# A change to a kernel

A Trainium2 kernel in Tile. Each change is traced through the code before it is run; then its result is given, and at the end why.

## The inputs

From the reference program:

~~~python
D_MODEL = 1024
BATCH = 1
SEQ = 256
DEPTH = 1
CHUNK = 64
Q_BLOCK = 128
ATT_WIDTH = D_MODEL // 2
ATT_HEAD_DIM = 64
ATT_HEADS = ATT_WIDTH // (2 * ATT_HEAD_DIM)
LRU_WIDTH = D_MODEL - ATT_WIDTH
LRU_BLOCKS = 8
LRU_BLOCK_DIM = LRU_WIDTH // LRU_BLOCKS
LRU_C = 8.0
CONV_WIDTH = 4
IN_COLS = 3 * ATT_WIDTH + 2 * LRU_WIDTH
N_EXPERTS = 32
TOP_K = 4
D_EXPERT = D_MODEL
SWIGLU_LIMIT = 7.0
SWIGLU_ALPHA = 1.702
EXPERT_BLOCK = 256
ALPHA = (2.0 * DEPTH) ** 0.25
BETA = (8.0 * DEPTH) ** -0.25
LN_EPS = 1e-5
SUBLN_EPS = 1e-5
kernel_name = "hybrid_diffattn_rglru_moe_deepnorm"
~~~

The reference program's inputs, by name, type and shape:

~~~text
x: float32 [1, 256, 1024]
ln0_g: float32 [1024]
ln0_b: float32 [1024]
w_in: float32 [1, 1024, 2560]
conv_w: float32 [1, 4, 512]
conv_b: float32 [1, 512]
w_rg_a: float32 [1, 8, 64, 64]
b_rg_a: float32 [1, 8, 64]
w_rg_x: float32 [1, 8, 64, 64]
b_rg_x: float32 [1, 8, 64]
lru_lambda: float32 [1, 512]
lam_q1: float32 [1, 64]
lam_k1: float32 [1, 64]
lam_q2: float32 [1, 64]
lam_k2: float32 [1, 64]
subln_g: float32 [1, 128]
w_out: float32 [1, 1024, 1024]
ln1_g: float32 [1, 1024]
ln1_b: float32 [1, 1024]
w_router: float32 [1, 1024, 32]
b_router: float32 [1, 32]
w_gu: float32 [1, 32, 1024, 2048]
b_gu: float32 [1, 32, 2048]
w_down: float32 [1, 32, 1024, 1024]
b_down: float32 [1, 32, 1024]
ln2_g: float32 [1, 1024]
ln2_b: float32 [1, 1024]
~~~

## The kernel

This version passes the check below. Parts that the changes do not touch are left out, as marked.

~~~python
import math
from contextlib import ExitStack
import concourse.bass as bass
import concourse.tile as tile
from concourse import mybir
from concourse._compat import with_exitstack
from concourse.masks import make_identity
F32 = mybir.dt.float32
F32R = mybir.dt.float32r
I32 = mybir.dt.int32
AF = mybir.ActivationFunctionType
OP = mybir.AluOpType
AX = mybir.AxisListType
ENG = mybir.EngineType
P = 128
D = 1024
T = 256
NT = T // P
KT = D // P
H = 4
NE = 32
CAP = 64
OCAP = 32
NX = 15
FIXED = 4
WIDE = 12
ALPHA = 2.0 ** 0.25
EPS = 1e-5
LAM_INIT = 0.8 - 0.6 * math.exp(-0.0)
BIG = 1e30
BIGGEST = 3.4028234663852886e38
NW1 = 6
LATE = 21
NPRE = 4
SLOTS = (0, 0, 0, 0, 2, 1, 0, 4, 0, 5)
NH = 6
NU = 4
FIN = (10, 12)
WARM = 9
SB = 4
LOP = ((0, 2, 3), (1, 3), (1, 3), (0, 1, 3), (0, 1, 2, 3), (0, 2), (1,))
RING = 1024
TKW = dict(schedule_with_timeline_sim=True)
GROUPS = [[e, e + 1] for e in range(0, NE, 2)]
@with_exitstack
def trunk(ctx, tc, x, ln0_g, ln0_b, w_in, conv_w, conv_b, w_rg_a, b_rg_a, w_rg_x, b_rg_x,
          lru_lambda, lam_q1, lam_k1, lam_q2, lam_k2, subln_g, w_out, ln1_g, ln1_b,
          w_router, b_router, w_gu, b_gu, w_down, b_down, ln2_g, ln2_b, out):
    nc = tc.nc
    ctx.enter_context(tc.manual_schedule(engines={ENG.PE, ENG.SP}))
    V, A, PE, G, SP = nc.vector, nc.scalar, nc.tensor, nc.gpsimd, nc.sync
    PSUM = bass.MemoryType.PSUM
    keep = ctx.enter_context(tc.tile_pool(name="keep", bufs=1))
    wpool = ctx.enter_context(tc.tile_pool(name="wpool", bufs=NW1, reuse_waits="tile"))
    sb, sa, sr = ExitStack(), ExitStack(), ExitStack()
    pb = sb.enter_context(tc.tile_pool(name="pb", bufs=1, side="right"))
    pr = sr.enter_context(tc.tile_pool(name="pr", bufs=1, side="right"))
    pa = sa.enter_context(tc.tile_pool(name="pa", bufs=1))
    s1p, s2p = ExitStack(), ExitStack()
    psp = s1p.enter_context(tc.tile_pool(name="psp", bufs=4, space=PSUM, side="right"))
    pss = s2p.enter_context(tc.tile_pool(name="pss", bufs=2, space=PSUM))
    wpool2 = []
    def f32(ap):
        return ap.bitcast(F32)
    def ps1(name):
        return psp.tile([P, 512], F32, tag="ps", name=name)
    def ps2(name):
        return pss.tile([P, 2, 512], F32, tag="sc", name=name)
    acc = [keep.tile([P, D], F32, name=f"acc{t}") for t in range(NT)]
    def kunit(t, name, shape=(P, D)):
        return keep.tile(list(shape), F32, tag=f"K{t}", name=name)
    def unit(tag, name, shape=(P, 4, T), dtype=F32):
        return pa.tile(list(shape), dtype, tag=tag, name=name)
    def wtile(name, pool=0):
        return (wpool, *wpool2)[pool].tile([P, 4096], F32, tag=f"w{pool}", name=name)
    def load_in(c, parts=1, between=()):
        src = w_in[0][:, c * 512:(c + 1) * 512].rearrange("(j p) n -> p j n", p=P)
        ws = []
        ww = wtile(f"win{c}").rearrange("p (h j n) -> p h j n", h=2, j=4)
        for h in range(2):
            w = ww[:, h]
            n = 4 // parts
            for i in range(0, 4, n):
                SP.dma_start(w[:, i:i + n], src[:, 4 * h + i:4 * h + i + n])
            ws.append(w)
            for dst, src_s in between if h == 0 else ():
                SP.dma_start(dst, src_s)
        return ws
    def load_out(c):
        ws = []
        ww = wtile(f"wout{c}").rearrange("p (h j n) -> p h j n", h=2, j=2)
        for h in range(2):
            w = ww[:, h]
            o = c * 512 + h * 256
            SP.dma_start(w, w_out[0][o:o + 256, :].rearrange("(j p) n -> p j n", p=P))
            ws.append(w)
        return ws
    def in_pair(c, jp):
        return win[c][jp // 2][:, 2 * (jp % 2):2 * (jp % 2) + 2]
    tmps = [pa.tile([P, 2, T], F32, tag="s", bufs=SB, name=f"xn{k2}") for k2 in range(SB)]
    wg = unit("W", "wg", (P, 2, 4, P))
    kT = unit("U1", "kT")
    qT = unit("U3", "qT")
    xo = unit("xo", "xo", (P, KT, T), F32R)
    lnb = [unit("A", "g0b", (P, D)), unit("B", "b0b", (P, D))]
    xc = unit("U4", "xc")
    xl = unit("U2", "xl", (P, 4, T + 3))
    distm = pa.tile([P, 384], F32, name="distm")
    lamt = pa.tile([1, 6, 64], F32, tag="s", bufs=SB, name="lamt")
    lamr, lam2 = lamt[:, 0:4], lamt[:, 4:6]
    rows_d = pa.tile([16, P], F32, tag="rows", name="rows_d")
    rows_c = pa.tile([32, P], F32, tag="rows", name="rows_c")
    rows_1 = keep.tile([16, P], F32, name="rows_1")
    row_s = pa.tile([1, P], F32, name="row_s")
    xf = x.rearrange("b (t p) d -> p (b t) d", p=P)
    xt = [kunit(t, f"x{t}") for t in range(NT)]
    for t in range(NT):
        for n in range(2):
            SP.dma_start(xt[t][:, n * 512:(n + 1) * 512], xf[:, t, n * 512:(n + 1) * 512])
    for i, r in enumerate((ln0_g, ln0_b)):
        SP.dma_start(rows_d[8 * i:8 * i + 8, :], r.rearrange("(k c) -> k c", c=P))
    win, wout = {}, {}
    win[0] = load_in(0, 2)
    lams4 = [(lamr[:, i, :], l) for i, l in enumerate((lam_q1, lam_k1, lam_q2, lam_k2))]
    win[1] = load_in(1)
    for dst, src in ((rows_c[0:16, :], conv_w[0].rearrange("w (b c) -> (w b) c", c=P)),
                     (rows_c[16:20, :], conv_b.rearrange("o (b c) -> (o b) c", c=P)),
                     (rows_c[20:24, :], b_rg_a[0].rearrange("(b two) d -> b (two d)", two=2)),
                     (rows_c[24:28, :], b_rg_x[0].rearrange("(b two) d -> b (two d)", two=2)),
                     (rows_c[28:32, :], lru_lambda.rearrange("o (b c) -> (o b) c", c=P))):
        SP.dma_start(dst, src)
    G.memset(wg, 0.0)
    wgs = [(wg[g * 64:(g + 1) * 64, i, :, g * 64:(g + 1) * 64],
            w[0].rearrange("(b two) c d -> two c b d", two=2)[g])
           for i, w in enumerate((w_rg_a, w_rg_x)) for g in range(2)]
    win[3] = load_in(3, between=lams4 + wgs)
    for i, r in enumerate((ln1_g, ln1_b)):
        SP.dma_start(rows_1[8 * i:8 * i + 8, :], r[0].rearrange("(k c) -> k c", c=P))
    SP.dma_start(row_s, subln_g)
    win[2] = load_in(2)
    win[4] = load_in(4)
    wout[0] = load_out(0)
    wr = pb.tile([P, KT, NE], F32, name="wr")
    SP.dma_start(wr.rearrange("p (d j) e -> p d (j e)", j=2), w_router[0].rearrange("(d p j) e -> p d (j e)", p=P, j=2))
    br = pb.tile([1, NE], F32, name="br")
    SP.dma_start(br, b_router)
    bgu = pa.tile([P, 2, 512], F32, tag="atto", name="bgu")
    bgs = [keep.tile([P, 512], F32R, name=f"bgu{i}") for i in range(2)]
    for b in range(2):
        for i in range(4):
            q = 2 * (i % 2) + b
            SP.dma_start(bgu[i * 32:(i + 1) * 32, b], b_gu[0][:, q * 512:(q + 1) * 512])
    wout[1] = load_out(1)
    nchunk = [0]
    W = {}
# ... lines 156 to 158 left out
    def by_register(ex):
        return (w_gu[0][bass.ds(ex, 1)].rearrange("o (d p j) n -> p (o d) (j n)", p=P, j=2),
                w_down[0][bass.ds(ex, 1)].rearrange("o (g b p j) n -> p (o g) b (j n)", g=2, p=P, j=2))
    rows = {}
    def rows_of(e):
        if e not in rows:
            if e < FIXED:
                rows[e] = (w_gu[0, e].rearrange("(d p j) n -> p d (j n)", p=P, j=2),
                           w_down[0, e].rearrange("(g b p j) n -> p g b (j n)", g=2, p=P, j=2))
            else:
                rows[e] = by_register(nc.values_load(who[0][0:1, e:e + 1], engines=[ENG.SP], min_val=0, max_val=NE - 1))
        return rows[e]
    who = []
    def load_chunk():
# ... lines 173 to 177 left out
        if h < NU:
            SP.dma_start(w, gu[:, h])
            for j in range(2):
                W[e, 2 * h + j] = w[:, j * 2 * D:(j + 1) * 2 * D]
            return
        for g in range(2):
            s = down[:, g, h - NU]
            c = KT + 2 * (h - NU) + g
            W[e, c] = w[:, g * 2 * D:(g + 1) * 2 * D]
            for q in (slice(0, D), slice(D, 2 * D)) if (i, g) == (len(seq) - 1, 1) else (slice(0, 2 * D),):
                SP.dma_start(W[e, c][:, q], s[:, q])
    def w_dn(e, m, j, c0, n):
        return W[e, KT + m % 2 * 2 + m // 2][:, j * D + c0:j * D + c0 + n]
    for _ in range(NPRE):
        load_chunk()
    ident = keep.tile([P, P], F32, name="ident")
    make_identity(nc, ident)
    warm = keep.tile([P, 1], F32, name="warm")
    eps_t = keep.tile([P, 1], F32, name="eps_t")
    V.memset(eps_t, EPS)
    zero_t = keep.tile([P, 1], F32, name="zero_t")
    V.memset(zero_t, 0.0)
    A.activation(warm, eps_t, AF.Sqrt)
    ones = keep.tile([P, P], F32, name="ones")
    G.memset(ones, 1.0)
# ... lines 203 to 206 left out
    before = pb.tile([P, P], F32, name="before")
# ... lines 208 to 210 left out
    iota2 = keep.tile([P, 2, CAP], F32, name="iota2")
# ... lines 212 to 214 left out
    def ln_var(st, name, pool):
        mv = pool.tile([P, 2], F32, tag="mv", bufs=2, name=f"mv_{name}")
        V.bn_aggr(mv, st)
        rs = pool.tile([P, 1], F32, tag="rs", bufs=2, name=f"rs_{name}")
        sq[name] = A.activation(rs, mv[:, 1:2], AF.Sqrt, bias=eps_t, scale=1.0)
        return mv, rs
    def ln_finish(st, name, pool):
        mv, rs = ln_var(st, name, pool)
        V.reciprocal(rs, rs)
        return mv, rs
    def split(hi, src, lo, eng=None, act=True):
        if act:
            A.activation(hi, src, AF.Copy)
        else:
            V.tensor_copy(hi, src)
        return (eng or V).tensor_sub(lo, src, f32(hi))
    def bcast_row(ps, rows, j, start=True, stop=True):
        PE.matmul(ps, ident[:16, j:j + 1].to_broadcast([16, P]), rows, start=start, stop=stop, skip_group_check=True)
    def pairs(ap):
        return ap.rearrange("p (d q j) -> p d j q", q=P, j=2)
    def small_transpose(dst, src, ps, rows):
        PE.matmul(ps[:, :rows], src, ident[:rows, :rows], start=True, stop=True)
        V.tensor_copy(dst, ps[:, :rows])
    def pieces(name):
        return [pr.tile([P, 1024], F32R, tag=tag, bufs=n, name=f"{tag}{name}") for tag, n in (("hi", 4), ("lo", 3))]
    halves = {}
    def f32hi(c, jp):
        halves[c, jp] = [t.rearrange("p (j n) -> p j n", j=2) for t in pieces(f"{c}_{jp}")]
        return halves[c, jp][0]
    def split_lo(c, jp):
        hi, lo = halves[c, jp]
        (G if jp in LOP[c] else V).tensor_sub(lo, in_pair(c, jp), f32(hi))
    def split_in(c):
        last = None
        for jp in range(4):
            hi, lo = [t.rearrange("p (j n) -> p j n", j=2) for t in pieces(f"{c}_{jp}")]
            i = split(hi, in_pair(c, jp), lo, G if jp in LOP[c] else V)
            halves[c, jp] = hi, lo
            if jp not in LOP[c]:
                last = i
        return last
    def split_out(c):
        for j in range(4):
            if (c, j) == (1, 3):
                hi = pr.tile([P, 1024], F32R, tag="hi", bufs=4, name="hio1_3")
                lo = keep.tile([P, D], F32R, tag="K1", name="loo1_3")
            else:
                hi, lo = pieces(f"o{c}_{j}")
            split(hi, wout[c][j // 2][:, j % 2], lo, G if j in LOP[5 + c] else V)
            halves[5 + c, j] = hi, lo
    lps = [ps2(f"lnb{i}") for i in range(2)]
    wps = [lps[1][:, i] for i in range(2)]
    def busy(n, ps=None):
        for i in range(n):
            PE.matmul(wps[0][:, :P] if ps is None else ps, ident, ident, start=True, stop=True)
    busy(WARM)
    gb = pa.tile([P, 2, KT], F32, name="gb")
    hold = pr.tile([P, 1024], F32R, tag="hi", bufs=4, name="hold")
    V.memset(f32(hold[:, 0:1]), 0.0)
    xh = pr.tile([P, KT, T], F32R, tag="xh", name="xh")
    pst = [psp.tile([P, 2, T], F32, tag="ps", name=f"xT{k2}") for k2 in range(4)]
    st0 = [pa.tile([P, 2, 6], F32, tag="st", bufs=2, name=f"st0_{t}") for t in range(NT)]
    def stats(t, h):
        V.bn_stats(st0[t][:, h], xt[t][:, h * 512:(h + 1) * 512])
    def rows_n(t, mv, rs):
        V.tensor_scalar(xt[t], xt[t], mv[:, 0:1], rs, op0=OP.subtract, op1=OP.mult)
        for k in range(KT):
            PE.transpose(pst[k // 2][:, k % 2, t * P:(t + 1) * P], xt[t][:, k * P:(k + 1) * P], ident)
    def lnb_rows(i, ks):
        for k in ks:
            bcast_row(lps[i][:, k // 4, k % 4 * P:(k % 4 + 1) * P], rows_d, i * KT + k, k % 4 == 0)
    def scaled(k2):
        tmp = tmps[k2]
        for j in range(2):
            k = 2 * k2 + j
            if k2 % 2 == 0:
                A.activation(tmp[:, j], pst[k2][:, j], AF.Identity, bias=gb[:, 1, k:k + 1], scale=gb[:, 0, k:k + 1])
            else:
                V.tensor_scalar(tmp[:, j], pst[k2][:, j], gb[:, 0, k:k + 1], gb[:, 1, k:k + 1],
                                op0=OP.mult, op1=OP.add)
        if k2 % 2 == 0:
            A.activation(xh[:, 2 * k2:2 * k2 + 2], tmp, AF.Copy)
        else:
            V.tensor_copy(xh[:, 2 * k2:2 * k2 + 2], tmp)
    def rest(k2):
        sl = slice(2 * k2, 2 * k2 + 2)
        return V.tensor_sub(xo[:, sl], tmps[k2], f32(xh[:, sl]))
    with tc.manual_schedule(engines={ENG.DVE, ENG.Activation}):
        stats(0, 0)
        stats(0, 1)
        mv0, rs0 = ln_var(st0[0], "ln0_0", pa)
        stats(1, 0)
        V.reciprocal(rs0, rs0)
        rows_n(0, mv0, rs0)
        stats(1, 1)
        mv1, rs1 = ln_var(st0[1], "ln0_1", pa)
        PE.matmul(wps[1][:, :16], rows_d, ident[:16, :16], start=True, stop=True)
        lnb_rows(0, range(4))
        A.activation(gb.rearrange("p r k -> p (r k)"), wps[1][:, :16], AF.Copy)
        A.activation(f32hi(0, 0), in_pair(0, 0), AF.Copy)
        V.reciprocal(rs1, rs1)
        rows_n(1, mv1, rs1)
        lnb_rows(0, range(4, 8))
        lnb_rows(1, range(8))
        split_lo(0, 0)
        A.activation(f32hi(0, 1), in_pair(0, 1), AF.Copy)
        scaled(1)
        scaled(0)
        rest(0)
        split_lo(0, 1)
        rest(1)
        A.activation(f32hi(0, 2), in_pair(0, 2), AF.Copy)
        split_lo(0, 2)
        scaled(3)
        scaled(2)
        rest(2)
        ln_xo = rest(3)
        ln_hi = A.activation(f32hi(0, 3), in_pair(0, 3), AF.Copy)
        split_lo(0, 3)
    def passes(c, jp, j, k, m):
        hi, lo = halves[c, jp]
        ms = slice(m * P, (m + 1) * P)
        return (hi[:, j, ms], xh[:, k]), (hi[:, j, ms], xo[:, k]), (lo[:, j, ms], xh[:, k])
    def proj(c, ps, ks, ms=(0, 1, 2, 3)):
        for k in ks:
            for m in ms:
                for i, (a, b) in enumerate(passes(c, k // 2, k % 2, k, m)):
                    PE.matmul(ps[m // 2][:, m % 2], a, b, start=k == 0 and m % 2 == 0 and i == 0,
                              stop=k == KT - 1 and i == 2, skip_group_check=True)
    def pj(c):
        return [psp.tile([P, 2, T], F32, tag="ps", name=f"pj{c}_{h}") for h in range(2)]
    with tc.issue_after(ln_hi.ins):
        for i in range(2):
            A.activation(lnb[i].rearrange("p (a b) -> p a b", a=2), lps[i], AF.Copy)
    ps = pj(0)
    proj(0, ps, range(KT))
    for h in range(2):
        A.activation(qT[:, 2 * h:2 * h + 2], ps[h], AF.Copy, scale=0.125)
    lo1 = split_in(1)
    ps = pj(1)
    proj(1, ps, range(KT))
    for h in range(2):
        A.activation(kT[:, 2 * h:2 * h + 2], ps[h], AF.Copy)
    with tc.issue_after(lo1.ins):
        for t in range(NT):
            for n in range(2):
                ns = slice(n * 512, (n + 1) * 512)
                V.tensor_mul(acc[t][:, ns], xt[t][:, ns], lnb[0][:, ns])
                V.tensor_add(acc[t][:, ns], acc[t][:, ns], lnb[1][:, ns])
    lams = pa.tile([1, 2], F32, name="lams")
    lam1 = pa.tile([1, 1], F32, name="lam1")
    lam = pa.tile([P, 1], F32, name="lam")
    with tc.issue_after(ln_xo.ins):
        V.tensor_mul(lam2, lamr[:, 0::2, :], lamr[:, 1::2, :])
    V.tensor_reduce(lams, lam2, axis=AX.X, op=OP.add)
    A.activation(lams, lams, AF.Exp)
    V.tensor_sub(lam1, lams[:, 0:1], lams[:, 1:2])
    V.tensor_scalar(lam1, lam1, LAM_INIT, None, op0=OP.add)
    ps = ps2("ps_lam")[:, 0]
    PE.matmul(ps[:, 0:1], ones[0:1, :], lam1, start=True, stop=True)
    V.tensor_copy(lam, ps[:, 0:1])
# ... lines 376 to 380 left out
    def scores(h):
        sc = ps2(f"sc{h}")
        for qt in range(NT):
            for m in range(2):
# ... lines 385 to 387 left out
        s = pa.tile([P, 2, 384], F32, tag="s", bufs=SB, name=f"s{h}")
        sm[h] = s
        V.scalar_tensor_tensor(s, distm[:, None, :].to_broadcast([P, 2, 384]), -(2.0 ** (-8.0 * (h + 1) / H)),
                               sc[:, :, :384], op0=OP.mult, op1=OP.add)
        mx = pa.tile([P, 2, 2], F32, tag="mx", bufs=2, name=f"mx{h}")
        zs = pa.tile([P, 2, 2], F32, tag="zs", bufs=2, name=f"zs{h}")
# ... lines 394 to 406 left out
    V.memset(xl[:, :, 0:3], 0.0)
    xps = pj(3)
    proj(3, xps, range(0, 1))
    scores(0)
    scores(1)
    proj(3, xps, range(1, 3))
    pc = pa.tile([P, 8, 4], F32, name="pc")
    small_transpose(pc.rearrange("p r b -> p (r b)"), rows_c, ps1("pc_ps"), 32)
    scores(2)
    proj(3, xps, range(3, 5))
    scores(3)
    proj(3, xps, range(5, 8))
    for h in range(2):
        A.activation(xl[:, 2 * h:2 * h + 2, 3:], xps[h], AF.Copy)
    split_in(2)
    for b in range(4):
# ... lines 423 to 426 left out
    csp = pa.tile([P, 4], F32, name="csp")
    e1 = pa.tile([P, 4], F32, name="e1")
    s1 = pa.tile([P, 4], F32, name="s1")
    z1 = pa.tile([P, 4], F32, name="z1")
    h1 = pa.tile([P, 4], F32, name="h1")
    ncsp = pa.tile([P, 4], F32, name="ncsp")
    V.scalar_tensor_tensor(e1, pc[:, 7], -1.0, pc[:, 7], op0=OP.mult, op1=OP.max)
    A.activation(e1, e1, AF.Exp, scale=-1.0)
# ... lines 435 to 449 left out
    vps = [ps1(f"v{t}") for t in range(NT)]
    def values(ks):
        for k in ks:
            hi, lo = halves[2, k // 2]
            for t in range(NT):
                ts = slice(t * P, (t + 1) * P)
                for i, (a, b) in enumerate(((xh[:, k, ts], hi[:, k % 2]), (xo[:, k, ts], hi[:, k % 2]),
                                            (xh[:, k, ts], lo[:, k % 2]))):
                    PE.matmul(vps[t], a, b, start=k == 0 and i == 0, stop=k == KT - 1 and i == 2)
    def weights_t(h):
        ps = ps1(f"aT{h}")
        for i in range(3):
            PE.transpose(ps[:, i * P:(i + 1) * P], sm[h][:, 0, i * P:(i + 1) * P], ident)
        A.activation(sm[h][:, 1], ps[:, :384], AF.Copy)
    r_t = unit("A", "r_t")
    i_t = unit("B", "i_t")
# ... lines 466 to 472 left out
    for which, dst, bi in ((0, r_t, 5), (1, i_t, 6)):
        for h in range(2):
            ps = psp.tile([P, 2, T], F32, tag="ps", name=f"gate{which}_{h}")
            for m in range(2):
                PE.matmul(ps[:, m], wg[:, which, 2 * h + m], xc[:, 2 * h + m], start=True, stop=True)
            for m in range(2):
                b = 2 * h + m
                with tc.issue_after(sm["exp"].ins):
                    sig = A.activation(dst[:, b], ps[:, m], AF.Sigmoid, bias=pc[:, bi, b:b + 1])
        values((6 + which,))
# ... lines 483 to 487 left out
    V.tensor_mul(i_t, i_t, xc)
    with tc.issue_after(sig.ins):
        for b in range(4):
            A.activation(th[:, b], r_t[:, b], AF.Tanh, scale=ncsp[:, b:b + 1])
# ... lines 492 to 494 left out
    V.scalar_tensor_tensor(th, a2, 1.0, th, op0=OP.add, op1=OP.mult)
    with tc.issue_after(v_out.ins):
        for b in range(2):
            V.tensor_copy(bgs[b], bgu[:, b])
            V.tensor_sub(bgs[b][64:128, :], bgu[64:128, b], f32(bgs[b][64:128, :]))
    two = keep.tile([P, 64], F32, name="two")
    G.tensor_add(two, ident[:, 0:64], ident[:, 64:128])
    gps = pj(4)
    proj(4, gps, range(0, 2))
    gsub = pa.tile([P, 1], F32, name="gsub")
    gb1 = keep.tile([P, 2, KT], F32, name="gb1")
    ps = ps1("gb1_ps")
    small_transpose(gsub, row_s, ps, 1)
    V.tensor_scalar(gsub, gsub, 1.0 - LAM_INIT, None, op0=OP.mult)
    ps = ps1("gb1_ps")
    for j in range(2):
        for h in range(2):
            PE.matmul(ps[h * 64:(h + 1) * 64, 8 * j:8 * j + 8], rows_1.rearrange("r (q j) -> r j q", j=2)[:, j],
                      ident[:16, :16].rearrange("r (d h) -> r h d", h=2)[:, h], start=True, stop=True)
    V.tensor_copy(gb1.rearrange("p r (d j) -> p j (r d)", j=2), ps[:, :16].rearrange("p (j q) -> p j q", j=2))
    on = unit("U2", "on", (P, NT, H, P))
    ms = pa.tile([P, NT, H], F32, name="ms")
    op = [ps2(f"op{qt}")[:, 0].rearrange("p (h c) -> p h c", h=H) for qt in range(NT)]
    for qt in range(NT):
        for h in range(H):
            for kt in range(qt + 1):
                PE.matmul(op[qt][:, h], sm[h][:, 1, (qt + kt) * P:(qt + kt + 1) * P], v_sb[:, kt, h * P:(h + 1) * P],
                          start=kt == 0, stop=kt == qt, skip_group_check=True)
    with tc.issue_after(aexp.ins):
        for qt in range(NT):
            for h in range(H):
# ... lines 526 to 528 left out
    for qt in range(NT):
        for h in range(H):
            V.tensor_scalar(on[:, qt, h], op[qt][:, h], ms[:, qt, h:h + 1], None, op0=OP.mult)
    with tc.issue_after(msq.ins):
        A.activation(th, th, AF.Sqrt)
    proj(4, gps, range(2, 6))
    wrg = pb.tile([P, KT, NE], F32, name="wrg")
    wrb = pb.tile([P, KT, NE], F32, name="wrb")
    wsum = pb.tile([P, 2, NE], F32, name="wsum")
    cwb = pb.tile([P, 2, NE], F32, name="cwb")
    G.tensor_mul(wrg, wr, gb1[:, 0, :, None].to_broadcast([P, KT, NE]))
    G.tensor_mul(wrb, wr, gb1[:, 1, :, None].to_broadcast([P, KT, NE]))
    V.tensor_reduce(wsum[:, 0], wrg.rearrange("p k e -> p e k"), axis=AX.X, op=OP.add)
    V.tensor_reduce(wsum[:, 1], wrb.rearrange("p k e -> p e k"), axis=AX.X, op=OP.add)
    atth = pa.tile([P, 4, T], F32R, tag="atth", name="atth")
    atto = pa.tile([P, 4, T], F32R, tag="atto", name="atto")
    for hh in range(2):
        atp = ps2(f"atp{hh}")[:, 0].rearrange("p (h t) -> p h t", h=2)
        for h in range(2):
            for qt in range(NT):
                PE.transpose(atp[:, h, qt * P:(qt + 1) * P], on[:, qt, 2 * hh + h], ident)
        hs = slice(2 * hh, 2 * hh + 2)
        A.activation(atth[:, hs], atp, AF.Identity, bias=zero_t, scale=gsub)
        att_lo = V.scalar_tensor_tensor(atto[:, hs], atp, gsub, f32(atth[:, hs]), op0=OP.mult, op1=OP.subtract)
    with tc.issue_after(att_lo.ins):
        V.tensor_mul(th, th, i_t)
    rec = unit("U4", "rec")
    for b in range(4):
        V.tensor_tensor_scan(rec[:, b], r_t[:, b], th[:, b], 0.0, op0=OP.mult, op1=OP.add)
    split_out(0)
    proj(4, gps, range(6, 8), (0, 1))
    proj(4, gps, range(6, 8), (2, 3))
    gl = kunit(1, "gl", (P, 4, T))
    rech = unit("A", "rech", dtype=F32R)
    reco = unit("B", "reco", dtype=F32R)
    with tc.issue_after(msq.ins):
        for h in range(2):
            hs = slice(2 * h, 2 * h + 2)
# ... lines 567 to 569 left out
    split_out(1)
    ps = ps2("cw_ps")[:, 0]
    PE.matmul(ps[:, :2 * NE], ones, wsum, start=True, stop=False, skip_group_check=True)
    PE.matmul(ps[:, NE:2 * NE], ones[0:1, :], br, start=False, stop=True, skip_group_check=True)
    V.tensor_copy(cwb, ps[:, :2 * NE].rearrange("p (a b) -> p a b", a=2))
    mix = [[ps1(f"mix{t}_{n}") for n in range(2)] for t in range(NT)]
    def out_mm(t, n, h, o, hl, first, last):
        ts, ns = slice(t * P, (t + 1) * P), slice(n * 512, (n + 1) * 512)
        for i, (a, b) in enumerate(((h[:, ts], hl[0][:, ns]), (o[:, ts], hl[0][:, ns]), (h[:, ts], hl[1][:, ns]))):
            PE.matmul(mix[t][n], a, b, start=first and i == 0, stop=last and i == 2)
    for j in range(4):
# ... lines 581 to 583 left out
    def out_rec(t, n, js=range(4)):
        for j in js:
            out_mm(t, n, rech[:, j], reco[:, j], halves[6, j], False, j == 3)
    pgu, begun, picks = [], {}, {}
    sgu, smc = ExitStack(), ExitStack()
    def open_pgu():
        pgu.append(sgu.enter_context(tc.tile_pool(name="pgu", bufs=3, space=PSUM, reuse_waits="tile")))
    swapped = {}
    def at_place(name, e):
        if e >= FIXED:
            return swapped[name]
        return {"pos": posm, "gate": gate, "two": two.rearrange("p (g c) -> p g c", g=2)}[name]
    def begin_gu(e, bs=range(2), pk=None):
        ps = begun.setdefault(e, {})
        if not ps:
            picks[e] = keep.tile([P, 2, CAP], F32R, tag="pick", bufs=2, name=f"pick{e}")
            src = pk[:, :, None] if pk is not None else at_place("two", e)[:, :, e:e + 1]
            A.activation(picks[e], src.to_broadcast([P, 2, CAP]), AF.Copy)
        for b in bs:
            ps[b] = pgu[-1].tile([P, 512], F32, tag="gu", name=f"h{e}_{b}")
            PE.matmul(ps[b], picks[e].rearrange("p g w -> p (g w)"), bgs[b], start=True, stop=False,
                      skip_group_check=True)
    def hint(label, cond):
        tc.mark_branch_hint_location(label, cond, [ENG.PE])
    n1 = [kunit(t, f"n1_{t}") for t in range(NT)]
    rT = pr.tile([P, KT, T], F32, tag="xh", name="rT")
    sel = keep.tile([P, NT, NE], F32, name="sel")
    gate = keep.tile([P, NT, NE], F32, name="gate")
    posm = keep.tile([P, NT, NE], F32, name="posm")
    st1 = [pb.tile([P, 2, 6], F32, tag="st", bufs=2, name=f"st1_{t}") for t in range(NT)]
    def residual(t, n):
        ns = slice(n * 512, (n + 1) * 512)
        V.scalar_tensor_tensor(acc[t][:, ns], acc[t][:, ns], ALPHA, mix[t][n], op0=OP.mult, op1=OP.add)
        V.bn_stats(st1[t][:, n], acc[t][:, ns])
    def rows_t(t, n):
        ps = ps2(f"rT{t}_{n}")[:, 0] if t == 0 else ps1(f"rT{t}_{n}")
        for j in range(4):
            k = n * 4 + j
            PE.transpose(ps[:, j * P:(j + 1) * P], pairs(acc[t])[:, k // 2, k % 2], ident)
        return A.activation(rT[:, n * 4:n * 4 + 4, t * P:(t + 1) * P], ps.rearrange("p (j n) -> p j n", j=4), AF.Copy)
    def logits(t, ps, ks=range(KT)):
        for k in ks:
            PE.matmul(ps, rT[:, k, t * P:(t + 1) * P], wrg[:, k], start=k == 0, stop=k == KT - 1)
    def small(tag, t, n):
        return pb.tile([P, n], F32, tag=tag, bufs=2, name=f"{tag}{t}")
    L, rem = [], []
    def top4(t, ps, mv, rs):
        nm, lb = small("nm", t, 1), small("lb", t, NE)
        m, z = small("m8", t, 8), small("z", t, NE + 4)
        l, r = keep.tile([P, NE + 4], F32, name=f"L{t}"), keep.tile([P, 2], F32, name=f"rem{t}")
# ... lines 634 to 645 left out
    def normal(t, mv, rs, nm=None):
        if nm is None:
            V.tensor_scalar(n1[t], acc[t], mv[:, 0:1], rs, op0=OP.subtract, op1=OP.mult)
        else:
            A.activation(n1[t], acc[t], AF.Identity, bias=nm, scale=rs)
        G.memset(acc[t], 0.0)
# ... lines 652 to 676 left out
    def hot_tile(es, n, tag):
        return keep.tile([P, NT, n], F32, tag=f"S{tag}", name=f"S{es[0]}")
    def hot_rows(S, t, width, pm, eng):
        for i in range(S.shape[-1] // width):
            last = eng.tensor_scalar(S[:, t, i * width:(i + 1) * width], iota2[:, 0, 0:width], pm[:, t, i:i + 1],
                                     None, op0=OP.is_equal)
        return last
    def gather(es, width, pm, eng, tag):
        S = hot_tile(es, len(es) * width, tag)
        for t in range(NT):
            hot_rows(S, t, width, pm, eng)
        return S, [], tag
    def gather_ps(S, ps, k, t, start):
        n = S.shape[-1]
        PE.matmul(ps[:, (k % 4) * n:(k % 4 + 1) * n], pairs(n1[t])[:, k // 2, k % 2], S[:, t],
                  start=start, stop=t == NT - 1, skip_group_check=True)
    def gather_out(S, xg, ps, k):
        n = S.shape[-1]
        o, s = xg[:, k % 4], ps[:, (k % 4) * n:(k % 4 + 1) * n]
        g, b = gb1[:, 0, k:k + 1], gb1[:, 1, k:k + 1]
        if k >= 4:
            V.tensor_scalar(o, s, g, b, op0=OP.mult, op1=OP.add)
        else:
            A.activation(o, s, AF.Identity, bias=b, scale=g)
    def gather_tile(S, tag, half):
        return wk.tile([P, 4, S.shape[-1]], F32, tag=f"xg{tag}", bufs=2 if tag == "o" else 3, name=f"xg{half}")
    def gather_mm(S, xg, tag, half):
        xg.append(gather_tile(S, tag, half))
        ps = mc("xg_ps")
        ks = range(half * 4, half * 4 + 4)
        for k in ks:
            for t in range(NT):
                gather_ps(S, ps, k, t, t == 0)
        for k in ks:
            gather_out(S, xg[half], ps, k)
    pos = [ps1(f"pos{t}")[:, :NE] for t in range(NT)]
    cps = ps1("cnt_ps")
    spx = ExitStack()
    px = spx.enter_context(tc.tile_pool(name="px", bufs=1, space=PSUM, reuse_waits="tile"))
    xps = [px.tile([P, 512], F32, name="xg_ps0")] + [ps1("xg_ps1")] * 3
    S0 = hot_tile(GROUPS[0], 2 * CAP, "g")
    def placed(t):
        V.scalar_tensor_tensor(posm[:, t], pos[t], 1.0, sel[:, t], op0=OP.add, op1=OP.mult)
        return hot_rows(S0, t, CAP, posm, V)
    PE.matmul(pos[0], before, sel[:, 0], start=True, stop=True)
    PE.matmul(pos[1], ones, sel[:, 0], start=True, stop=False)
    placed(0)
    busy(2, cps[:, P:2 * P])
    top4(1, lg[1], mv1, rs1)
    PE.matmul(pos[1], before, sel[:, 1], start=False, stop=True)
# ... lines 727 to 731 left out
    cnt = keep.tile([P, NE], F32, name="cnt")
    with tc.issue_after(hot.ins):
        V.tensor_copy(cnt, cps[:, :NE])
    sr.close()
    sb.close()
    loop = ExitStack()
    wk = loop.enter_context(tc.tile_pool(name="wk", bufs=2, side="right", reuse_waits="tile"))
# ... lines 739 to 745 left out
    for i in range(5):
        wpool2.append(ctx.enter_context(tc.tile_pool(name=f"wpool{i + 2}", bufs=1, reuse_waits="tile")))
        if i == 2:
            bd = wpool2[2].tile([P, 2 * D], F32, name="bd")
    for _ in range(len(SLOTS) - NPRE):
        load_chunk()
    SP.dma_start(bd[:NE, :D], b_down[0])
    SP.dma_start(bd[NE:NE + 1, :D], ln1_b)
    SP.dma_start(bd[:1, D:], ln1_g)
    s1p.close()
    pdn = loop.enter_context(tc.tile_pool(name="pdn", bufs=1, space=PSUM, reuse_waits="tile", side="right"))
    pmc = [smc.enter_context(tc.tile_pool(name="pmc", bufs=3, space=PSUM, reuse_waits="tile", side="right"))]
    def mc(name):
        return pmc[-1].tile([P, 512], F32, tag="gu", name=name)
    def gu_mm(e, xg, o, mid=None):
        if e not in begun or len(begun[e]) < 2:
            begin_gu(e, [b for b in range(2) if b not in begun.get(e, {})])
        ps = begun.pop(e)
        order = [(k, b) for k in range(KT - 2) for b in range(2)]
        order += [(k, b) for b in range(2) for k in range(KT - 2, KT)]
        for i, (k, b) in enumerate(order):
            if mid:
                mid(i)
            for g in range(2):
                c0 = g * D + b * 512
                PE.matmul(ps[b][g * CAP:(g + 1) * CAP], xg[k // 4][:, k % 4, o:o + CAP],
                          W[e, k][:, c0:c0 + 512],
                          start=False, stop=k == KT - 1, skip_group_check=True)
        return ps
    def swiglu(e, ps, b, g):
        ns = slice(b * 256, (b + 1) * 256)
        l = wk.tile([P, 256], F32, tag="l", name=f"l{e}")
        s = wk.tile([P, 256], F32, tag="sg", name=f"sg{e}")
        V.tensor_scalar(g[:, ns], ps[b][:, 0::2], 7.0, None, op0=OP.min)
        A.activation(s, g[:, ns], AF.Sigmoid, scale=1.702)
        V.tensor_scalar(l, ps[b][:, 1::2], 7.0, -7.0, op0=OP.min, op1=OP.max)
        V.scalar_tensor_tensor(l, l, 1.0, g[:, ns], op0=OP.add, op1=OP.mult)
        V.tensor_mul(g[:, ns], l, s)
    def act_t(e, g, b, at):
        ps = mc(f"actT_ps{e}")
        gj = g[:, b * 256:(b + 1) * 256].rearrange("p (u j) -> p j u", j=2)
        for j in range(2):
            PE.transpose(ps[:, j * P:(j + 1) * P], gj[:, j], ident)
        A.activation(at, ps[:, :2 * P].rearrange("p (c n) -> p c n", c=2), AF.Copy)
    def gtile(e):
        return wk.tile([P, 512], F32, tag="g", bufs=1, name=f"g{e}")
    def down_mm(e, at, ps, c):
        b, g = c // 2, c % 2
        for j in range(2):
            for n in range(2):
                gs = slice((n + e) % 2 * CAP, (n + e) % 2 * CAP + CAP)
                PE.matmul(ps[n][gs], at[:, 2 * b + j, g * CAP:(g + 1) * CAP], w_dn(e, 2 * g + b, j, n * 512, 512),
                          start=c + j == 0, stop=c + j == 4, skip_group_check=True)
    def dtiles(e):
        return [pdn.tile([P, 512], F32, tag=f"dn{n}", name=f"y{e}_{n}") for n in range(2)]
    def ytile(e, n):
        return wk.tile([P, 512], F32, tag=f"y{n}", bufs=1, name=f"ysb{e}_{n}")
    def gate_rows(e):
        sg = wk.tile([P, NT, 3 * CAP], F32, tag="sgate", bufs=1, name=f"sgate{e}")
        for i in range(3):
            for t in range(NT):
                o = e + i % 2
                G.tensor_scalar(sg[:, t, i * CAP:(i + 1) * CAP], iota2[:, 0], at_place("pos", e)[:, t, o:o + 1],
                                at_place("gate", e)[:, t, o:o + 1], op0=OP.is_equal, op1=OP.mult)
        return sg
    def gate_t(e, sg):
        ps = mc(f"gt_ps{e}").rearrange("p (n t) -> p n t", n=2)
        for n in range(2):
            for t in range(NT):
                PE.transpose(ps[:, n, t * P:(t + 1) * P], sg[:, t, n * CAP:n * CAP + P], ident)
        gt = wk.tile([P, 2, T], F32, tag="gtT", bufs=1, name=f"gtT{e}")
        A.activation(gt, ps, AF.Copy)
        return gt
    def combine(t, n, y, gt, pp):
        PE.matmul(pp, gt[:, n, t * P:(t + 1) * P], y, start=True, stop=True)
        ns = slice(n * 512, (n + 1) * 512)
        V.tensor_add(acc[t][:, ns], acc[t][:, ns], pp)
    star = wk.tile([P, NE], F32, tag="star", bufs=1, name="star")
    start = wk.tile([P, NE], F32, tag="start", bufs=1, name="start")
    upto = wk.tile([P, NE], F32, tag="upto", bufs=1, name="upto")
    posx = wk.tile([P, NT, NE], F32, tag="posx", bufs=1, name="posx")
    todo_x = wk.tile([1, NX + 1], I32, tag="todo_x", bufs=1, name="todo_x")
    def plan():
        def tmp(n=1):
            return wk.tile([P, n, NE], F32, tag="l", bufs=2, name="tmp")
        m8 = wk.tile([P, 8], F32, tag="mx", bufs=1, name="m8")
# ... lines 832 to 838 left out
        lst = wk.tile([1, NE + 1], F32, tag="pm", name="lst")
# ... lines 840 to 848 left out
        who.append(wk.tile([1, NE + 1], I32, tag="who", bufs=1, name="who"))
        V.tensor_copy(who[0], lst)
        sw = star[:, None, :].to_broadcast([P, 2, NE])
        for name in ("pos", "gate", "two"):
            src = at_place(name, 0)
            dst = swapped[name] = wk.tile([P, 2, NE], F32, tag=f"{name}_s", bufs=1, name=f"{name}_s")
            d = tmp(2)
            V.tensor_sub(d, src[:, :, WIDE:WIDE + 1].to_broadcast([P, 2, NE]), src)
            V.tensor_mul(d, d, sw)
            V.tensor_add(dst, src, d)
# ... lines 859 to 861 left out
    def plan_rest():
        xs = wk.tile([P, NE], F32, tag="sg", name="xs")
        past = wk.tile([P, NE], F32, tag="l", bufs=2, name="past")
# ... lines 865 to 874 left out
        le = wk.tile([1, NX, NE], F32, tag="l", bufs=2, name="le")
        lst = wk.tile([1, NX + 1], F32, tag="pm", name="lst")
        V.tensor_tensor(le, upto[:1, None, :].to_broadcast([1, NX, NE]),
                        iota2[:1, 0, :NX, None].to_broadcast([1, NX, NE]), op=OP.is_lt)
        V.tensor_copy(lst[:, 0:1], upto[:1, NE - 1:])
        V.tensor_reduce(lst[:, 1:], le, axis=AX.X, op=OP.add)
        V.tensor_scalar(lst[:, 1:], lst[:, 1:], float(NE - 1), None, op0=OP.min)
        V.tensor_copy(todo_x, lst)
    def extra(i):
        key = f"x{i}"
        gu, down = by_register(nc.values_load(todo_x[0:1, i + 1:i + 2], engines=[ENG.SP], min_val=0, max_val=NE - 1))
        for h in range(NH):
            w = wtile(f"w{key}_{h}", SLOTS[nchunk[0] % len(SLOTS)] if i == 0 else (2, 1, 4, 5)[(6 * i + h) % 4])
            nchunk[0] += 1
            if h < NU:
                SP.dma_start(w, gu[:, h])
                for j in range(2):
                    W[key, 2 * h + j] = w[:, j * 2 * D:(j + 1) * 2 * D]
            else:
                for g in range(2):
                    c = KT + 2 * (h - NU) + g
                    W[key, c] = w[:, g * 2 * D:(g + 1) * 2 * D]
                    SP.dma_start(W[key, c], down[:, g, h - NU])
        m = wk.tile([P, NE], F32, tag="mx", bufs=1, name=f"m{key}")
        V.tensor_scalar(m, upto, float(i), None, op0=OP.is_gt)
        V.scalar_tensor_tensor(m, start, float(i), m, op0=OP.is_le, op1=OP.mult)
        pm, gm = [wk.tile([P, NT], F32, tag=tag, bufs=1, name=f"{tag}{key}") for tag in ("pmx", "gmx")]
        for dst, src in ((pm, posx), (gm, gate)):
            tmp = wk.tile([P, NT, NE], F32, tag="l", bufs=2, name=f"t{key}")
            V.tensor_mul(tmp, src, m[:, None, :].to_broadcast([P, NT, NE]))
            V.tensor_reduce(dst, tmp, axis=AX.X, op=OP.add)
        V.tensor_scalar(pm, pm, -float(i * CAP), None, op0=OP.add)
        tmp = wk.tile([P, 2, NE], F32, tag="l", bufs=2, name=f"p{key}")
        pk = wk.tile([P, 2], F32, tag="pkx", bufs=1, name=f"pk{key}")
        V.tensor_mul(tmp, two.rearrange("p (g c) -> p g c", g=2), m[:, None, :].to_broadcast([P, 2, NE]))
        V.tensor_reduce(pk, tmp, axis=AX.X, op=OP.add)
        S = hot_tile([key], 2 * CAP, "g")[:, :, :CAP]
        sg = wk.tile([P, NT, 2 * CAP], F32, tag="sg", bufs=2, name=f"sgate{key}")
# ... lines 913 to 918 left out
        for half in range(2):
            ps = mc("xg_ps")
            ks = range(half * 4, half * 4 + 4)
            for k in ks:
                for t in range(NT):
                    gather_ps(S, ps, k, t, t == 0)
            for k in ks:
                gather_out(S, xg[half], ps, k)
        ps = mc(f"gt_ps{key}")
        for t in range(NT):
            PE.transpose(ps[:, t * P:(t + 1) * P], sg[:, t], ident)
        gt = wk.tile([P, T], F32, tag="gto", bufs=1, name=f"gtT{key}")
        A.activation(gt, ps[:, :T], AF.Copy)
        begin_gu(key, pk=pk)
        h = gu_mm(key, xg, 0)
# ... lines 934 to 936 left out
        at = wk.tile([P, 4, P], F32, tag="actT", bufs=1, name=f"actT{key}")
        for b in range(2):
            act_t(key, g, b, at[:, 2 * b:2 * b + 2])
        ps = mc(f"y{key}")
        for c in range(4):
            b, g = c // 2, c % 2
            for j in range(2):
                for n in range(2):
                    PE.matmul(ps[n * CAP:(n + 1) * CAP], at[:, 2 * b + j, g * CAP:(g + 1) * CAP],
                              w_dn(key, 2 * g + b, j, n * 512, 512),
                              start=c + j == 0, stop=c + j == 4, skip_group_check=True)
        y = ytile(key, 1)
        A.activation(y, ps, AF.Copy)
        for t in range(NT):
            for n in range(2):
                ns = slice(n * CAP, (n + 1) * CAP)
                PE.matmul(fps[t][n], gt[ns, t * P:(t + 1) * P], y[ns], start=False, stop=True, skip_group_check=True)
    wide = {}
    def at_wide(label, *parts):
        with tc.If(wide["n"] > CAP, preferred_fallthrough_block=True, label=label):
            for part in parts:
                part()
    def wide_begin():
        e = WIDE
        pm = wk.tile([P, NT, 1], F32, tag="pm", name="pmw")
# ... lines 962 to 965 left out
        sg = wk.tile([P, NT, P], F32, tag="sg", name="sgatew")
        for t in range(NT):
            V.tensor_scalar(sg[:, t, :OCAP], iota2[:, 0, 0:OCAP], pm[:, t, 0:1], at_place("gate", e)[:, t, e:e + 1],
                            op0=OP.is_equal, op1=OP.mult)
            V.tensor_copy(sg[:, t, OCAP:].rearrange("p (g c) -> p g c", c=OCAP),
                          sg[:, t, None, :OCAP].to_broadcast([P, P // OCAP - 1, OCAP]))
        ps = mc("gtw_ps")
        for t in range(NT):
            PE.transpose(ps[:, t * P:(t + 1) * P], sg[:, t], ident)
        gt = wk.tile([P, T], F32, tag="gto", bufs=1, name="gtTw")
        A.activation(gt, ps[:, :T], AF.Copy)
        pick = wk.tile([P, 2, P], F32R, tag="l", name="pickw")
        V.memset(f32(pick), 0.0)
# ... lines 979 to 981 left out
        for b in range(2):
            PE.matmul(h, pick[:, b], bgs[b], start=b == 0, stop=False, skip_group_check=True)
        wide.update(xg=xg[1], gt=gt, h=h)
    def wide_mm(d):
        for k in (2 * d, 2 * d + 1):
            for g in range(P // OCAP):
                PE.matmul(wide["h"][g * OCAP:(g + 1) * OCAP], wide["xg"][k // 4][:, k % 4], W[WIDE, k][:, g * 512:(g + 1) * 512],
                          start=False, stop=k == KT - 1, skip_group_check=True)
    def wide_act():
        wide["g"] = wk.tile([P, 256], F32, tag="go", bufs=1, name="gw")
        swiglu("w", [wide["h"]], 0, wide["g"])
    def wide_down():
        ng, n = P // OCAP, 256
        ao = wk.tile([P, 2, P], F32, tag="l", name="actTw")
        act_t("w", wide["g"], 0, ao)
        ps = mc("yw_ps")
# ... lines 998 to 1002 left out
        y = wk.tile([P, n], F32, tag="l", name="yw")
# ... lines 1004 to 1012 left out
    def extras(n, i=0):
        with tc.If(n > i, preferred_fallthrough_block=True, label=f"extra{i}"):
            extra(i)
            if i < NX - 1:
                extras(n, i + 1)
    where = {e: (i, j) for i, g in enumerate(GROUPS) for j, e in enumerate(g)}
    xgs = {0: (S0, [xg0], "g")}
    def need(i, eng, half):
        if i < len(GROUPS):
            es = GROUPS[i]
            if i not in xgs:
                xgs[i] = gather(es, CAP, at_place("pos", es[0])[:, :, es[0]:es[-1] + 1], eng, "g")
            gather_mm(*xgs[i], half)
    def start_acc(n):
        w = bd
        ns = slice(n * 512, (n + 1) * 512)
        gT = wk.tile([NE + 1, T], F32, tag="l", name=f"gT{n}")
        ps = mc(f"gT{n}")
# ... lines 1031 to 1050 left out
    def ahead(e, h):
        while nchunk[0] < min(len(seq), NH * e + h + len(SLOTS)):
            load_chunk()
    def first(e, mid=None):
        gi, gj = where[e]
        ps = gu_mm(e, xgs[gi][1], gj * CAP, mid)
        ahead(e, NU)
        g = gtile(e)
        for b in range(2):
            swiglu(e, ps, b, g)
        return g
    def finish(t):
        if pend:
            for n in range(2):
                combine(t, n, pend[0][n], pend[1], mc(f"cb{e}_{n}"))
    pend = None
    for e in range(NE - 1):
# ... lines 1068 to 1085 left out
        at = wk.tile([P, 4, P], F32, tag="actT", bufs=1, name=f"actT{e}")
# ... lines 1087 to 1108 left out
    pgu.append(loop.enter_context(tc.tile_pool(name="pend", bufs=2, space=PSUM, reuse_waits="tile")))
    pmc.append(pgu[-1])
    pfin = loop.enter_context(tc.tile_pool(name="pfin", bufs=1, space=PSUM, reuse_waits="tile"))
    fps = [[pfin.tile([P, 512], F32, tag=f"fin{t}_{n}", name=f"fin{t}_{n}") for n in range(2)] for t in range(NT)]
    def fin(t, a, b, ns=range(2), start=False, stop=False):
        for n in ns:
            PE.matmul(fps[t][n], a if a is ident else a[:, n, t * P:(t + 1) * P],
                      b[n] if a is not ident else b[:, n * 512:(n + 1) * 512],
                      start=start, stop=stop, skip_group_check=True)
# ... lines 1118 to 1126 left out
    at2 = wk.tile([P, 4, P], F32, tag="xgg", bufs=3, name=f"actT{e}")
# ... lines 1128 to 1136 left out
    of = out.rearrange("b (t p) d -> p (b t) d", p=P)
# ... lines 1138 to 1146 left out
    st2 = [wk.tile([P, 2, 6], F32, tag="st2", name=f"st2_{t}") for t in range(NT)]
    def scaled_rows(t, n):
        ns = slice(n * 512, (n + 1) * 512)
        mv, rs = ln2[t]
        V.scalar_tensor_tensor(acc[t][:, ns], fps[t][n], mv[:, 0:1], lnc[0][:, ns], op0=OP.subtract, op1=OP.mult)
        V.scalar_tensor_tensor(acc[t][:, ns], acc[t][:, ns], rs, lnc[1][:, ns], op0=OP.mult, op1=OP.add)
    with tc.manual_schedule(engines={ENG.DVE, ENG.Activation}):
# ... lines 1154 to 1163 left out
        nm = wk.tile([P, 1], F32, bufs=1, name="nm")
# ... lines 1165 to 1169 left out
        A.activation(a, fps[1][1], AF.Identity, bias=nm, scale=rs)
# ... lines 1171 to 1179 left out
_INS = ['x', 'ln0_g', 'ln0_b', 'w_in', 'conv_w', 'conv_b', 'w_rg_a', 'b_rg_a', 'w_rg_x', 'b_rg_x',
        'lru_lambda', 'lam_q1', 'lam_k1', 'lam_q2', 'lam_k2', 'subln_g', 'w_out', 'ln1_g', 'ln1_b',
        'w_router', 'b_router', 'w_gu', 'b_gu', 'w_down', 'b_down', 'ln2_g', 'ln2_b']
_OUTS = [((1, 256, 1024), 'float32')]
def kernel(**inputs):
# ... lines 1185 to 1191 left out
    for name in _INS:
        a = _np.ascontiguousarray(inputs[name])
        arrays[f"in_{name}_dram"] = a
        args.append(nc.dram_tensor(f"in_{name}_dram", a.shape, _mybir.dt.from_np(a.dtype), kind="ExternalInput").ap())
    for i, (shape, dtype) in enumerate(_OUTS):
        dt = _mybir.dt.from_np(_np.dtype(dtype))
        args.append(nc.dram_tensor(f"out_{i}_dram", shape, dt, kind="ExternalOutput").ap())
# ... lines 1199 to 1203 left out
~~~

## The check

Each version is built for the chip and then run in the instruction-level simulator with its race detector on. The run must end, and the outputs must be finite and agree with the reference within bounds. A version can fail by a data race, a semaphore race, a deadlock, NaN or inf, wrong values, a read of memory that it has not written, or a refusal by the build. The simulator fills memory that was never written with NaN and refuses most reads of bytes that still belong to an earlier tile. Tile gives a tile its slot at its first write; tiles of one tag take their slots in the order in which the code first writes them, while other ready work may be reordered; a deadlock over slots is found when the kernel is built.

## Change 1, to the kernel above

~~~diff
--- before.py
+++ after.py
@@ -38,7 +38,7 @@
 FIN = (10, 12)
 WARM = 9
 SB = 4
-LOP = ((0, 2, 3), (1, 3), (1, 3), (0, 1, 3), (0, 1, 2, 3), (0, 2), (1,))
+LOP = ((3,), (1, 3), (1, 3), (0, 1, 3), (0, 1, 2, 3), (0, 2), (1,))
 RING = 1024
 TKW = dict(schedule_with_timeline_sim=True)
 GROUPS = [[e, e + 1] for e in range(0, NE, 2)]
@@ -134,6 +134,8 @@
             w[0].rearrange("(b two) c d -> two c b d", two=2)[g])
            for i, w in enumerate((w_rg_a, w_rg_x)) for g in range(2)]
     win[3] = load_in(3, between=lams4 + wgs)
+    for i, r in enumerate((ln0_g, ln0_b)):
+        SP.dma_start(lnb[i], r.rearrange("(o c) -> o c", o=1).to_broadcast([P, D]))
     for i, r in enumerate((ln1_g, ln1_b)):
         SP.dma_start(rows_1[8 * i:8 * i + 8, :], r[0].rearrange("(k c) -> k c", c=P))
     SP.dma_start(row_s, subln_g)
@@ -228,8 +230,6 @@
         else:
             V.tensor_copy(hi, src)
         return (eng or V).tensor_sub(lo, src, f32(hi))
-    def bcast_row(ps, rows, j, start=True, stop=True):
-        PE.matmul(ps, ident[:16, j:j + 1].to_broadcast([16, P]), rows, start=start, stop=stop, skip_group_check=True)
     def pairs(ap):
         return ap.rearrange("p (d q j) -> p d j q", q=P, j=2)
     def small_transpose(dst, src, ps, rows):
@@ -262,8 +262,7 @@
                 hi, lo = pieces(f"o{c}_{j}")
             split(hi, wout[c][j // 2][:, j % 2], lo, G if j in LOP[5 + c] else V)
             halves[5 + c, j] = hi, lo
-    lps = [ps2(f"lnb{i}") for i in range(2)]
-    wps = [lps[1][:, i] for i in range(2)]
+    wps = [ps2(f"warm{i}")[:, 0] for i in range(2)]
     def busy(n, ps=None):
         for i in range(n):
             PE.matmul(wps[0][:, :P] if ps is None else ps, ident, ident, start=True, stop=True)
@@ -280,9 +279,6 @@
         V.tensor_scalar(xt[t], xt[t], mv[:, 0:1], rs, op0=OP.subtract, op1=OP.mult)
         for k in range(KT):
             PE.transpose(pst[k // 2][:, k % 2, t * P:(t + 1) * P], xt[t][:, k * P:(k + 1) * P], ident)
-    def lnb_rows(i, ks):
-        for k in ks:
-            bcast_row(lps[i][:, k // 4, k % 4 * P:(k % 4 + 1) * P], rows_d, i * KT + k, k % 4 == 0)
     def scaled(k2):
         tmp = tmps[k2]
         for j in range(2):
@@ -309,13 +305,11 @@
         stats(1, 1)
         mv1, rs1 = ln_var(st0[1], "ln0_1", pa)
         PE.matmul(wps[1][:, :16], rows_d, ident[:16, :16], start=True, stop=True)
-        lnb_rows(0, range(4))
         A.activation(gb.rearrange("p r k -> p (r k)"), wps[1][:, :16], AF.Copy)
         A.activation(f32hi(0, 0), in_pair(0, 0), AF.Copy)
         V.reciprocal(rs1, rs1)
         rows_n(1, mv1, rs1)
-        lnb_rows(0, range(4, 8))
-        lnb_rows(1, range(8))
+        busy(4)
         split_lo(0, 0)
         A.activation(f32hi(0, 1), in_pair(0, 1), AF.Copy)
         scaled(1)
@@ -329,7 +323,7 @@
         scaled(2)
         rest(2)
         ln_xo = rest(3)
-        ln_hi = A.activation(f32hi(0, 3), in_pair(0, 3), AF.Copy)
+        A.activation(f32hi(0, 3), in_pair(0, 3), AF.Copy)
         split_lo(0, 3)
     def passes(c, jp, j, k, m):
         hi, lo = halves[c, jp]
@@ -343,9 +337,6 @@
                               stop=k == KT - 1 and i == 2, skip_group_check=True)
     def pj(c):
         return [psp.tile([P, 2, T], F32, tag="ps", name=f"pj{c}_{h}") for h in range(2)]
-    with tc.issue_after(ln_hi.ins):
-        for i in range(2):
-            A.activation(lnb[i].rearrange("p (a b) -> p a b", a=2), lps[i], AF.Copy)
     ps = pj(0)
     proj(0, ps, range(KT))
     for h in range(2):
~~~

### Trace

1. Hunks in order.
- `LOP[0]` becomes `(3,)`: the engine of `split_lo(0, jp)` for jp 0 and 2 moves from GpSimd to VectorE.
- Two DMAs on SP write `lnb[0]` (tag A) and `lnb[1]` (tag B) from `ln0_g` and `ln0_b`, partition-broadcast, [P, D].
- `bcast_row` is deleted.
- `lps` is deleted; `wps` becomes the first bank of two tiles `warm0` and `warm1`, tag `sc`, bufs 2.
- `lnb_rows` is deleted together with its three calls; `busy(4)` replaces the last two.
- `ln_hi` is no longer bound.
- The two ScalarE copies from `lps` into `lnb` disappear, with their `issue_after`.

2. Engine move. For c=0 the calls are `split_lo(0,0)`, `(0,1)`, `(0,2)`, `(0,3)`. jp 1 was already on V, 0 and 2 move there, and 3 remains on G. The instruction is `tensor_sub(lo, in_pair, f32(hi))`: two SBUF inputs starting at partition 0, an F32R output in SBUF, the same form as jp 1. `split_in` indexes LOP only with 1 and 2, and `split_out` with 5 and 6, so nothing else changes. All inputs start in one quadrant, so the different-quadrant hang condition in the Trainium skill's VectorE page is not met.

3. Can the fixed V and A orders now block? V after the change: `rows_n(1)`, lo(0,0), scaled(1), rest(0), lo(0,1), rest(1), lo(0,2), scaled(3), rest(2), rest(3). A: gb copy, hi(0,0), hi(0,1), scaled(0), hi(0,2), scaled(2), hi(0,3).
- lo(0,0) waits for hi(0,0), which follows the gb copy on A. The gb copy needs the PE matmul from `rows_d`, which stands after the t=0 transposes, and those need only V work already done.
- lo(0,1) waits for hi(0,1), before scaled(0) on A.
- lo(0,2) waits for hi(0,2), which follows scaled(0); scaled(0) needs `pst[0]` and gb, not a later V instruction.
- scaled(2) on A needs a tag `s` slot, looked at in step 4.
No edge runs backwards.

4. Slots of the tags touched by that order.
- `lo`, bufs 3: lo(0,0), (0,1), (0,2) take the three without waiting. lo(0,3) waits for the matmuls on lo(0,0), and it sits on G, outside the V order. Had 3 moved to V, the last instruction of V's block would wait for that slot; it did not.
- `hi`, bufs 4: `hold`, hi(0,0), hi(0,1), hi(0,2), then hi(0,3) takes the slot of `hold`, whose only access is the early memset.
- `s`, bufs 4: `lamt` is first written by DMA, then tmps 1, 0, 3; tmps 2 is fifth. rest(0) and rest(1) precede it and free tmps 0 and 1. Both need V to pass lo(0,1), which step 3 closed.

5. The new DMA. Source: `r.rearrange("(o c) -> o c", o=1)` on a length-1024 vector (the same vectors accept `"(k c) -> k c"`, so they are 1-D) gives [1,1024]; broadcast gives [128,1024] with step 0 on dim 0. Destination: `lnb[i]` is made by `unit(..., (P, D))`, exactly [128,1024], each element named once. The Trainium skill's DMA page allows a source to repeat, and there is no cast, both F32. Rows are 4096 contiguous bytes, so descriptors per engine are far below 65,535. SP is an HWDGE issuer and is used for plain copies. Legal.

6. Does `lnb` hold the same values? Before, chunk k of `lps[i]` went to `[:, k // 4, k % 4 * P:...]`. k=0 lands at columns 0..127, k=5 at 512+128..767, k=7 at 896..1023, each being row `i*8+k` of `rows_d`, that is elements 128k..128k+127. That is natural order, identical to the DMA. The consumer `V.tensor_mul(acc, xt, lnb[0])` and the add with `lnb[1]` keep gamma and beta in place: the loop is `(ln0_g, ln0_b)`.

7. Who orders the DMA with its readers and with the next tag owners? `tensor_mul` and `tensor_add` read tile `lnb[i]`, written under that name, so the tracked read-after-write gives the wait. `r_t = unit("A")` and `i_t = unit("B")` are first written later in the code and follow the release of `lnb` after the last `tensor_add`. The DMA is the first writer of both tags in the printed order, so it waits for no earlier tile of those tags.

8. Can SP stand still before that DMA? `rows_d` and `rows_c` share tag `rows` with bufs 1, so the `rows_c` DMA waits for all readers of `rows_d`. Readers used to include the 16 broadcast matmuls; now only `PE.matmul(wps[1][:, :16], rows_d, ...)` remains among printed lines. Its PE predecessors are `busy(WARM)` and the t=0 transposes, fed by `xt` and `ident`; the x DMAs are already ahead on SP. Weight tiles: win 0, 1, 3, 2, 4 and wout 0 are exactly six of `NW1 = 6`, so no wait up to there. `wout[1]` needs `win[0]` freed by f32hi and split_lo of c=0; these depend on x, `rows_d` and `win[0]`, all issued earlier. No cycle, and the `rows` release is earlier than before.

9. PSUM. `warm0` and `warm1` are [P,2,512], two banks each, tag `sc` with two slots: the same four banks that `lps` held. `busy` writes `wps[0][:, :P]`, 128 columns of warm0; the `rows_d` matmul writes warm1, 16 columns. ScalarE copies `wps[1][:, :16]` while `busy(4)` may run, but the banks differ, so there is no collision. Every one of these matmuls is start=True, and the gb copy reads only the 16 columns written. The rest of both tiles is unread.

10. Later `sc` tiles: `ps_lam` is the third and sc0 the fourth. `ps_lam` waits for warm0 or warm1, last used by `busy(4)` or the gb copy, both before proj(0). The printed later `busy(2, cps[:, P:2 * P])` passes its own destination, so it does not touch a retired `wps[0]`.

11. Removed names. `lps`, `lnb_rows`, `ln_hi` and `bcast_row` have no surviving use in the printed lines. The blocks left out (203-206, 376-380, 1138-1146 and others) could name one; that cannot be judged. The wait attached to the deleted copies, PE to A on `lps`, protected only data that no longer exists.

12. `busy(4)` operands: `ident` both ways, [P,128] output in one bank, long since written. The rewrite of warm0 follows the earlier busy matmuls on the same PE queue, which complete in program order.

13. Weighing. No fault follows from any step. The riskiest new access is the broadcast DMA into `lnb`; it is closed by the `unit(..., (P, D))` shape, by the tracked read in `V.tensor_mul(acc[t][:, ns], xt[t][:, ns], lnb[0][:, ns])`, and by the natural column order. Next is V order with lo on VectorE, closed by lo(0,3) staying on G. The remaining doubt is a removed name in unprinted lines. The forecast is that the version passes.

Verdict before the run: it passes the check (chance of passing: 91 in 100).

### Result

The version passed the check. It also gave the right result on a Trainium2 chip.

## Why change 1 passed

A near version deadlocked:

~~~text
DeadlockException: Deadlock detected!
Tile pick2_1716 (needed by I-1717, InstActivation from kernel.py::603) is waiting for a slot of tag 'pick' of pool 'keep' (bufs=2); all of that tag's slots are held by pick0_1316, pick1_1553.
Tile rows_c_95 (needed by I-114, InstDMACopy from kernel.py::131) is waiting for a slot of tag 'rows' of pool 'pa' (bufs=1); all of that tag's slots are held by rows_d_94.
If the tiles on a line above must be live at the same time, raise bufs= for their tag or give some of them another tag.
  line 1201, in kernel: with _tile.TileContext(nc, **TKW) as tc:
~~~

From that version to this one (the hunks that bear on the fault; 6 others are left out):

~~~diff
--- before.py
+++ after.py
@@ -281,7 +280,4 @@
         for k in range(KT):
             PE.transpose(pst[k // 2][:, k % 2, t * P:(t + 1) * P], xt[t][:, k * P:(k + 1) * P], ident)
-    def lnb_rows(i, ks):
-        for k in ks:
-            bcast_row(lps[i][:, k // 4, k % 4 * P:(k % 4 + 1) * P], rows_d, i * KT + k, k % 4 == 0)
     def scaled(k2):
         tmp = tmps[k2]
@@ -344,11 +339,5 @@
         return [psp.tile([P, 2, T], F32, tag="ps", name=f"pj{c}_{h}") for h in range(2)]
     ps = pj(0)
-    for k2 in range(4):
-        proj(0, ps, (2 * k2, 2 * k2 + 1))
-        if k2 < 2:
-            lnb_rows(1, range(4 * k2, 4 * k2 + 4))
-    with tc.issue_after(ln_hi.ins):
-        for i in range(2):
-            A.activation(lnb[i].rearrange("p (a b) -> p a b", a=2), lps[i], AF.Copy)
+    proj(0, ps, range(KT))
     for h in range(2):
         A.activation(qT[:, 2 * h:2 * h + 2], ps[h], AF.Copy, scale=0.125)
~~~

The easiest place to break is the one-slot tag `rows`. SP issues in code order, so the `rows_c` DMA holds everything behind it until every reader of `rows_d` is done. Here the only printed reader left is `PE.matmul(wps[1][:, :16], rows_d, ident[:16, :16], ...)`. It stands on PE before any `proj` and needs only x, `ident` and `rows_d`. `lnb` now comes by DMA, so no later reader exists.

The near version issued `lnb_rows(1, range(4 * k2, 4 * k2 + 4))` after `proj(0, ps, (2 * k2, 2 * k2 + 1))`. Those readers of `rows_d` stood behind projection matmuls in PE's manual order. The message names the result: `rows_c_95` waits while `rows_d_94` holds the slot. The rest of the cycle is likely this: `proj` needs `xh` from `scaled`, which writes `tmps` of tag `s`. `lamt`, same tag, is written earlier in the code by a DMA that SP reaches only after `rows_c`, so `tmps` must wait for it. The `pick2_1716` line is likely a consequence. The slot rule comes from the message and the stated Tile order, not from a skill page. The original kernel was protected because `lnb_rows(1, range(8))` preceded all of `proj(0)`.

The trace in hindsight. The forecast was right. Step 8 decided it: one early reader of `rows_d` remains, so `rows_c` is freed.

Step 2 is false in "`split_in` indexes LOP only with 1 and 2": `proj(3, ...)` and `proj(4, ...)` read `halves` of c=3 and c=4, which no printed line fills, so left-out lines must do that, most likely with `split_in(3)` and `split_in(4)`. Those use `LOP[3]` and `LOP[4]`, which the change leaves alone, so the conclusion of the step stands.

Step 4 is false in "Both need V to pass lo(0,1)": `rest(0)` stands before `split_lo(0, 1)`; only `rest(1)` stands after it.

Step 8 is false in "these depend on x, `rows_d` and `win[0]`": `split_lo(0, 3)` reuses the first `lo` slot, so it needs `proj(0)` matmuls, hence `tmps`, which come after the `lamt` DMA in tag `s`. That DMA precedes `wout[1]` on SP, so no cycle follows.

Step 11 rested on left-out lines; the pass settles that doubt about removed names, and the legality of the broadcast DMA in step 5.

To carry over. When reads of a one-slot tile move on an in-order engine, check whether anything ahead of them needs a DMA queued behind the DMA that waits for that slot, counting the first-write order of shared tags such as `s` as an edge.
